# A change to a kernel

A Trainium2 kernel in Tile for eight cores. Each change is traced through the code before it is run; then its result is given, and at the end why.

## The inputs

From the reference program:

~~~python
D_MODEL = 1024
BATCH = 1
SEQ = 512
DEPTH = 2
CHUNK = 64
HEAD_DIM = 64
ROPE_THETA = 10000.0
EPS = 1e-6
NEG = -1e30
SWA_WINDOW = 128
SWA_CHUNKS = SWA_WINDOW // CHUNK
SWA_Q_HEADS = 8
SWA_KV_HEADS = 2
SWA_GROUP = SWA_Q_HEADS // SWA_KV_HEADS
SWA_WIDTH = SWA_Q_HEADS * HEAD_DIM
SWA_KV_WIDTH = SWA_KV_HEADS * HEAD_DIM
SSM_WIDTH = 256
SSM_GROUP_CH = 16
SSM_GROUPS = SSM_WIDTH // SSM_GROUP_CH
SSM_STATE = 64
SSM_DT_MIN = 1e-3
SSM_DT_MAX = 1e-1
FOX_HEADS = 4
FOX_WIDTH = FOX_HEADS * HEAD_DIM
FOX_BLOCK = 128
MIX_WIDTH = SWA_WIDTH + SSM_WIDTH + FOX_WIDTH
D_FF = 2816
IN_SIZES = (SWA_WIDTH, SWA_KV_WIDTH, SWA_KV_WIDTH, SSM_WIDTH, FOX_WIDTH, FOX_WIDTH, FOX_WIDTH, FOX_HEADS)
IN_WIDTH = sum(IN_SIZES)
IN_SPLITS = tuple(int(s) for s in np.cumsum(IN_SIZES)[:-1])
MIX_SPLITS = (SWA_WIDTH, SWA_WIDTH + SSM_WIDTH)
kernel_name = "hymba_swa_s5_fox_macaron_trunk"
~~~

The reference program's inputs, by name, type and shape, before any split over the cores:

~~~text
x: bfloat16 [1, 512, 1024]
norm_gains: bfloat16 [2, 6, 1024]
ffn1_gate: bfloat16 [2, 1024, 2816]
ffn1_up: bfloat16 [2, 1024, 2816]
ffn1_down: bfloat16 [2, 2816, 1024]
w_in: bfloat16 [2, 1024, 1796]
swa_sinks: bfloat16 [2, 8]
ssm_lambda_re: bfloat16 [2, 16, 64]
ssm_lambda_im: bfloat16 [2, 16, 64]
ssm_log_dt: bfloat16 [2, 16]
ssm_b_re: bfloat16 [2, 16, 64, 16]
ssm_b_im: bfloat16 [2, 16, 64, 16]
ssm_c_re: bfloat16 [2, 16, 16, 64]
ssm_c_im: bfloat16 [2, 16, 16, 64]
ssm_d: bfloat16 [2, 256]
ssm_glu_w: bfloat16 [2, 256, 256]
ssm_glu_b: bfloat16 [2, 256]
fox_f_bias: bfloat16 [2, 4]
mix_norm_gain: bfloat16 [2, 1024]
w_out: bfloat16 [2, 1024, 1024]
ffn2_gate: bfloat16 [2, 1024, 2816]
ffn2_up: bfloat16 [2, 1024, 2816]
ffn2_down: bfloat16 [2, 2816, 1024]
~~~

## The kernel

This version passes the check below. Parts that the changes do not touch are left out, as marked.

~~~python
import contextlib
import heapq
import math
import ml_dtypes
import numpy as np
from concourse import mybir
import concourse.bass as bass
BF = mybir.dt.bfloat16
F32 = mybir.dt.float32
AF = mybir.ActivationFunctionType
ALU = mybir.AluOpType
AX = mybir.AxisListType
W8 = ("core_a", "core_b", "hbm")
G8 = [list(range(8))]
EPS = 1e-6
NEG = -1e30
MAGIC = 12582912.0
DEPTH = 2
FT = (128, 128, 96)
class Tasks:
    HOP = 0.16
    def __init__(self, banks):
        self.free = {}
        self.now = 0.0
        self.heap = []
        self.n = 0
        self.wants = {}
        self.banks = banks
        self.bank_queue = []
    def spawn(self, gen, t=None):
        ev = Event()
        self._push(self.now if t is None else t, gen, ev)
        return ev
    def _push(self, t, gen, ev, late=0):
        self.n += 1
        heapq.heappush(self.heap, (t, late, self.n, gen, ev))
    def run(self):
        while self.heap:
            t, _, _, gen, ev = heapq.heappop(self.heap)
            self.now = t
            if gen in self.wants:
                f = self.free.get(self.wants[gen], 0.0)
                if f > t + 1e-6:
                    self._push(f, gen, ev, 1)
                    continue
                del self.wants[gen]
            try:
                y = next(gen)
            except StopIteration:
                ev.fire(self, t)
                continue
            if isinstance(y, Event):
                if y.time is None:
                    y.waiters.append((t, gen, ev))
                else:
                    self._push(max(t, y.time), gen, ev)
            elif y == "bank":
                if self.banks:
                    self.banks -= 1
                    self._push(t, gen, ev)
                else:
                    self.bank_queue.append((t, gen, ev))
            elif y == "free":
                if self.bank_queue:
                    t2, g2, e2 = self.bank_queue.pop(0)
                    self._push(max(t, t2), g2, e2)
                else:
                    self.banks += 1
                self._push(t, gen, ev)
            elif isinstance(y, str):
                self.wants[gen] = y
                self._push(t, gen, ev, 1)
            elif isinstance(y, Lock):
                if y.held:
                    y.queue.append((t, gen, ev))
                else:
                    y.held = True
                    self._push(t, gen, ev)
            else:
                for eng, dur in y:
                    if eng is not None:
                        t = max(t, self.free.get(eng, 0.0))
                        self.free[eng] = t + dur
                        t += self.HOP
                    t += dur
                self._push(t, gen, ev)
        assert not self.bank_queue
class Lock:
    def __init__(self):
        self.held = False
        self.queue = []
    def release(self, tasks):
        self.held = bool(self.queue)
        if self.queue:
            t, gen, ev = self.queue.pop(0)
            tasks._push(max(t, tasks.now), gen, ev)
class Event:
    def __init__(self):
        self.time = None
        self.waiters = []
    def fire(self, tasks, t):
        self.time = t
        for t2, gen, ev in self.waiters:
            tasks._push(max(t, t2), gen, ev)
def input_shard_spec():
    spec = {
# ... lines 107 to 150 left out
def kernel(tc, ins, outs):
# ... lines 152 to 158 left out
    with contextlib.ExitStack() as es:
# ... lines 160 to 162 left out
        ps = es.enter_context(tc.psum_pool(name="ps", bufs=1))
        tasks = Tasks(8)
        heavy = Lock()
        def bank(shape, dt=F32, name="bank"):
            return ps.tile(list(shape), dt, tag="bank", bufs=8, name=name)
        def wk(shape, dt, name, s, bufs=1):
            return work.tile(list(shape), dt, tag=f"{name}_{s}", name=name, bufs=bufs)
        def fl(t):
            return t[:].rearrange("p a b -> p (a b)")
        def r8(ap):
            return ap.rearrange("p (r f) -> p r f", r=8)
# ... lines 174 to 176 left out
        ident_t = const.tile([128, 128], BF, name="ident")
        pair_t = const.tile([128, 128], F32, name="pair")
        grow = const.tile([128, 128], BF, name="grow")
        h = [const.tile([128, 2, 128], F32, name=f"h{s}") for s in range(2)]
        hx = [work.tile([32, 1024], BF, tag=t_, name="hx") for t_ in ("Pf_x", "gst")]
        def load_x(s):
            nc.sync.dma_start(out=hx[s][:], in_=x[0, bass.ds(pid * 32 + s * 256, 32), :])
        grow2 = const.tile([24, 128], BF, name="grow2")
# ... lines 185 to 188 left out
        raw = const.tile([128, 5, 2], BF, name="ssm_raw")
# ... lines 190 to 196 left out
        ones_b = const.tile([128, 128], BF, name="ones_b")
        nc.vector.memset(ones_b[:], 1.0)
        negrow = const.tile([1, 64], BF, name="negrow")
        nc.vector.memset(negrow[:], NEG)
        mhalf = const.tile([128, 4], F32, name="mhalf")
        nc.vector.memset(mhalf[:], -0.5)
        epsv = const.tile([128, 3], F32, name="epsv")
        nc.vector.memset(epsv[:, 0:2], EPS)
        nc.vector.memset(epsv[:, 2:3], 16 * EPS)
        warm = const.tile([33, 4], F32, name="warm")[32:33, :]
        nc.scalar.activation(warm[:], mhalf[32:33, :], AF.Exp)
        ss = [const.tile([128, 4], F32, name=f"ss{s}") for s in range(2)]
        gT = const.tile([128, 96], F32, name="gT")
        gT2 = const.tile([128, 24], F32, name="gT2")
        hglub = const.tile([128, 4], F32, name="hglub")
        gmix = const.tile([128, 2, 8], F32, name="gmix")
        def prep_gains():
            yield "bank"
            gt_ps = bank([128, 96], BF, name="gt_ps")
            nc.tensor.transpose(gt_ps[:], grow[0:96, :], ident[0:96, 0:96])
            nc.vector.tensor_copy(gT[:], gt_ps[:])
            yield "free"
            yield [("pe", 0.1), ("dve", 0.2)]
        def load_gains2():
            nc.sync.dma_start(out=grow2[0:16, 0:64], in_=mg[:, 0:512].rearrange("l (r p) -> l r p", p=64))
            nc.sync.dma_start(out=grow2[0:8, 64:128], in_=mg[:, 768:1024].rearrange("l (r p) -> l r p", p=64))
            nc.sync.dma_start(out=grow2[16:20, :], in_=mg[:, 512:768].rearrange("l (k p) -> l k p", p=128))
            nc.sync.dma_start(out=grow2[20:24, :], in_=ins["ssm_glu_b"].rearrange("l (k p) -> l k p", p=128))
        def prep_gains2():
            yield "bank"
            gt_ps = bank([128, 24], BF, name="gt_ps")
            nc.tensor.transpose(gt_ps[:], grow2[:], ident[0:24, 0:24])
            nc.vector.tensor_copy(gT2[:], gt_ps[:])
            yield "free"
            nc.vector.tensor_scalar(hglub[:], gT2[:, 20:24], 0.5, None, ALU.mult)
            for l in range(2):
                nc.vector.tensor_copy(gmix[0:64, l, :], gT2[0:64, 8 * l:8 + 8 * l])
                nc.vector.tensor_copy(
                    gmix[64:128, l, :].rearrange("p (d t) -> p d t", t=2),
                    gT2[64:128, 4 * l:4 + 4 * l].unsqueeze(2).to_broadcast([64, 4, 2]),
                )
            yield [("pe", 0.1), ("dve", 0.2)]
        def gpre(l, i):
            return gT[:, (l * 6 + i) * 8:(l * 6 + i) * 8 + 8]
        last_loads = []
        load_after = []
        def load(free=False, **kw):
            d = nc.sync.dma_start(**kw)
            if not free:
                tc.add_manual_dep(
                    d.ins, load_after.pop() if load_after else last_loads[-2].ins.name,
                    mybir.DependencyInfo(mybir.DependencyClass.Sync, mybir.DependencyReason.DATA),
                    reason="few weight loads in flight",
                )
            last_loads.append(d)
        def load_gpost(l, i):
            gp = wp.tile([128, 2, 128], BF, name=f"gpost{l}{i}")
# ... lines 254 to 269 left out
        def load_ffn(l, f, free=False):
            w = {}
            for nm in ("gate", "up"):
                w[nm] = wp.tile([128, 8, 352], BF, name=f"w_{nm}{l}{f}")
            for k0, k1 in ((0, 3), (3, 6), (6, 8)):
                for nm in ("gate", "up"):
                    src = ins[f"{f}_{nm}"][l].rearrange("(k p) c -> p k c", p=128)
                    load(out=w[nm][:, k0:k1], in_=src[:, k0:k1], free=free)
            w["load_down"] = lambda: load_down(w, l, f)
            return w
        def load_down(w, l, f):
            wd = wp.tile([128, 3, 1024], BF, name=f"w_down{l}{f}")
            for t in range(3):
                m = FT[t]
                load(out=wd[0:m, t], in_=ins[f"{f}_down"][l, t * 128:t * 128 + m])
            w["down"] = wd
        def load_mix(l):
            w = {}
            wi = wp.tile([128, 8, 417], BF, name=f"w_in{l}")
# ... lines 289 to 302 left out
            glu = wp.tile([128, 2, 256], BF, name=f"glu{l}")
            load(out=glu[:], in_=ins["ssm_glu_w"][l].rearrange("(k p) d -> p k d", p=128))
            wo = wp.tile([128, 8, 1024], BF, name=f"w_out{l}")
# ... lines 306 to 311 left out
            wob = wp.tile([128, 2, 1024], BF, name=f"w_outb{l}")
# ... lines 313 to 319 left out
        def mix_state():
            w = {n: Event() for n in ("decay", "ssm", "swa", "fox")}
            w["KS"] = work.tile([64, 512], BF, name="KS")
            w["KF"] = work.tile([128, 512], BF, name="KF")
            w["V"] = work.tile([128, 4, 128], BF, name="V")
            w["Vsw"] = work.tile([128, 4, 64], BF, name="Vsw")
            w["lf"] = work.tile([128, 4], F32, name="lf")
            w["lft"] = work.tile([128, 1], F32, name="lft")
            w["gst"] = work.tile([128, 2, 512], BF, tag="gst", name="gst")
            nc.gpsimd.memset(w["KF"][64:128, :], 0.0)
            nc.gpsimd.memset(w["Vsw"][64:128, 0, :], 0.0)
            return w
        bb = const.tile([128, 2, 2, 16], BF, name="ssm_bb")
        cb = const.tile([32, 2, 2, 64], BF, name="ssm_cb")
        draw = const.tile([128, 2, 2], BF, name="draw")
        def load_ssm():
            q = nc.sync
            q.dma_start(out=raw[:, 3], in_=ins["swa_sinks"][:, 0].unsqueeze(0).to_broadcast([128, 2]))
            for j, nm in enumerate(("ssm_b_re", "ssm_b_im")):
                q.dma_start(out=bb[:, j], in_=ins[nm].rearrange("l g p c -> (g p) l c"))
            for j, nm in enumerate(("ssm_c_re", "ssm_c_im")):
                q.dma_start(out=cb[:, j], in_=ins[nm].rearrange("l g c p -> (g c) l p"))
            for b in range(4):
                q.dma_start(out=draw[b * 32:(b + 1) * 32, 0], in_=ins["ssm_d"].rearrange("l c -> c l"))
            q.dma_start(out=draw[:, 1], in_=ins["fox_f_bias"][:, 0].unsqueeze(0).to_broadcast([128, 2]))
        def ssm_tiles(l):
            return dict(
                tabA=const.tile([128, 2, 512], BF, name=f"tabA{l}"),
                tabB=const.tile([128, 2, 512], BF, name=f"tabB{l}"),
                mag=const.tile([128, 1], F32, name=f"mag{l}"),
                sc=const.tile([128, 16], F32, name=f"ssm_sc{l}"),
                bT=const.tile([128, 2, 128], BF, name=f"bT{l}"),
                cT=const.tile([128, 4, 32], BF, name=f"cT{l}"),
                dcol=const.tile([128, 2], F32, name=f"dcol{l}"),
                dd=const.tile([128, 32], BF, name=f"dd{l}"),
                sink=const.tile([128, 2], F32, name=f"sink{l}"),
            )
        LR, LI, DT, F, T0, T1, NR, NI, DEN, ZR, ZI = range(11)
        def ssm_angles():
            v = nc.vector
            ang = const.tile([128, DEPTH, 2, 48], F32, name="ssm_ang")
            rnd = const.tile([128, DEPTH, 2, 48], F32, name="ssm_rnd")
            for l in range(DEPTH):
                sc, mag = sps[l]["sc"], sps[l]["mag"]
                def c(i):
                    return sc[:, i:i + 1]
                v.tensor_scalar(c(LR), raw[:, 0, l:l + 1], -1e-4, None, ALU.min)
                v.tensor_copy(c(LI), raw[:, 1, l:l + 1])
                nc.scalar.activation(c(DT), raw[:, 2, l:l + 1], AF.Exp)
                nc.scalar.activation(mag[:], c(LR), AF.Exp, scale=c(DT))
                v.tensor_tensor(c(F), c(LI), c(DT), ALU.mult)
                yield [("dve", 0.4), ("act", 0.5)]
                v.tensor_scalar(c(F), c(F), 1.0 / (2 * math.pi), None, ALU.mult)
                v.tensor_scalar(c(T0), c(F), MAGIC, MAGIC, ALU.add, ALU.subtract)
                v.tensor_tensor(c(F), c(F), c(T0), ALU.subtract)
                yield [("dve", 0.3)]
                v.tensor_scalar(ang[:, l, 0], iota[:], c(F), 0.25, ALU.mult, ALU.add)
                v.tensor_scalar(ang[:, l, 1], iota[:], c(F), None, ALU.mult)
                yield [("dve", 0.2)]
            v.tensor_scalar(rnd[:], ang[:], MAGIC, MAGIC, ALU.add, ALU.subtract)
            v.tensor_tensor(ang[:], ang[:], rnd[:], ALU.subtract)
            yield [("dve", 0.5)]
            nc.scalar.activation(trig[:], ang[:], AF.Sin, scale=6.283185)
            yield [("act", 1.6)]
        def ssm_prep(l, sp):
            v = nc.vector
            dcol, sink, mag, tabA, tabB = sp["dcol"], sp["sink"], sp["mag"], sp["tabA"], sp["tabB"]
            sc = sp["sc"]
            def c(i):
                return sc[:, i:i + 1]
            tr = trig[:, l]
            ta = work.tile([128, 32, 16], F32, tag="Pf_x", name="ssm_ta")
            tb = work.tile([128, 32, 16], F32, tag="gst", name="ssm_tb")
            for j in range(2):
                for t, (a_, b_) in ((ta, (0, j)), (tb, (1, 1 - j))):
                    v.tensor_tensor(
                        t[:],
                        tr[:, a_, 0:32].unsqueeze(2).to_broadcast([128, 32, 16]),
                        tr[:, b_, 32:48].unsqueeze(1).to_broadcast([128, 32, 16]),
                        ALU.mult,
                    )
                    yield [("dve", 0.6)]
                v.tensor_tensor(
                    tabA[:, j].rearrange("p (a b) -> p a b", b=16), ta[:], tb[:], ALU.add if j else ALU.subtract
                )
                yield [("dve", 0.6)]
            v.tensor_scalar(tabB[:, 0], tabA[:, 1], -1.0, None, ALU.mult)
            yield [("dve", 0.2)]
            v.tensor_copy(tabB[:, 1], tabA[:, 0])
            yield [("dve", 0.2)]
            po = nc.vector
            po.tensor_tensor(c(NR), mag[:], tr[:, 0, 33:34], ALU.mult)
            po.tensor_tensor(c(NI), mag[:], tr[:, 1, 33:34], ALU.mult)
            po.tensor_tensor(c(T0), c(LR), c(LR), ALU.mult)
            yield [("dve", 0.25)]
            po.tensor_scalar(c(NR), c(NR), -1.0, None, ALU.add)
            po.tensor_tensor(c(T1), c(LI), c(LI), ALU.mult)
            po.tensor_tensor(c(DEN), c(T0), c(T1), ALU.add)
            yield [("dve", 0.25)]
            v.reciprocal(c(DEN), c(DEN))
            po.tensor_tensor(c(T0), c(NR), c(LR), ALU.mult)
            po.tensor_tensor(c(T1), c(NI), c(LI), ALU.mult)
            po.tensor_tensor(c(ZR), c(T0), c(T1), ALU.add)
            yield [("dve", 0.25)]
            po.tensor_tensor(c(T0), c(NR), c(LI), ALU.mult)
            po.tensor_tensor(c(T1), c(NI), c(LR), ALU.mult)
            po.tensor_tensor(c(ZI), c(T1), c(T0), ALU.subtract)
            yield [("dve", 0.25)]
            po.tensor_tensor(c(ZR), c(ZR), c(DEN), ALU.mult)
            po.tensor_tensor(c(ZI), c(ZI), c(DEN), ALU.mult)
            yield [("dve", 0.25)]
            bt = work.tile([128, 2, 16], F32, name="ssm_bt")
            bblk = work.tile([128, 2, 32], BF, name="ssm_bblk")
            bblk4 = work.tile([128, 2, 4, 32], BF, name="ssm_bblk4")
            nc.gpsimd.memset(bblk[:], 0.0)
            v.tensor_scalar(bt[:, 0], bb[:, 1, l], c(ZI), None, ALU.mult)
            v.tensor_scalar(bt[:, 1], bb[:, 0, l], c(ZI), None, ALU.mult)
            yield [("dve", 0.3)]
            for g in range(2):
                p = slice(g * 64, (g + 1) * 64)
                v.scalar_tensor_tensor(bblk[p, 0, g * 16:(g + 1) * 16], bb[p, 0, l], sc[p, ZR:ZR + 1], bt[p, 0], ALU.mult, ALU.subtract)
                v.scalar_tensor_tensor(bblk[p, 1, g * 16:(g + 1) * 16], bb[p, 1, l], sc[p, ZR:ZR + 1], bt[p, 1], ALU.mult, ALU.add)
            yield [("dve", 0.4)]
            v.tensor_copy(bblk4[:], bblk[:].unsqueeze(2).to_broadcast([128, 2, 4, 32]))
            yield [("dve", 0.2)]
            bT, cT = sp["bT"], sp["cT"]
            nc.gpsimd.memset(cT[:], 0.0)
            for j in range(2):
                yield "bank"
                pt = bank([128, 128], BF, name="bT_ps")
                nc.tensor.transpose(pt[:], bblk4[:, j].rearrange("p b c -> p (b c)"), ident)
                yield [("pe", 0.1)]
                v.tensor_copy(bT[:, j, :], pt[:])
                yield "free"
                yield "bank"
                pt = bank([64, 32], BF, name="cT_ps")
                nc.tensor.transpose(pt[:], cb[:, j, l, :], ident[0:32, 0:32])
                yield [("pe", 0.1)]
                for g in range(2):
                    cs = slice(g * 16, (g + 1) * 16)
                    p = slice(g * 64, (g + 1) * 64)
                    v.tensor_copy(cT[p, 2 * j, cs], pt[:, cs])
                    v.tensor_scalar(cT[p, 2 * j + 1, cs], pt[:, cs], -1.0, None, ALU.mult)
                yield "free"
                yield [("dve", 0.4)]
        def ssm_skip(l, sp):
            v = nc.vector
            dcol, sink = sp["dcol"], sp["sink"]
            v.tensor_copy(dcol[:], draw[:, :, l])
            sp["fb"] = dcol[:, 1:2]
            v.tensor_scalar(sp["dd"][:], same, dcol[:, 0:1], None, ALU.mult)
            v.tensor_copy(sink[:, 0:1], raw[:, 3, l:l + 1])
            v.tensor_scalar(sink[:, 1:2], raw[:, 3, l:l + 1], 8.0, None, ALU.mult)
            yield [("dve", 0.4)]
        def sum_h(s):
            junk = wk([128, 256], BF, "junk", "x", 2)
            nc.scalar.activation(junk[:], fl(h[s]), AF.Square, accum_out=ss[s][:, 3:4])
            yield [("act", 0.4)]
            nc.vector.tensor_scalar(ss[s][:, 3:4], ss[s][:, 3:4], 256 * EPS, None, ALU.add)
            yield [("dve", 0.07)]
        def first_norm(s):
            yield from sum_h(s)
            yield "bank"
            st = bank([128, 1], F32, name="st0")
            nc.tensor.matmul(st[:], pair, ss[s][:, 3:4], start=True, stop=True)
            yield [("pe", 0.1)]
            vv = wk([128, 1], F32, "v", s)
            nc.vector.tensor_copy(vv[:], st[:])
            yield "free"
            yield [("dve", 0.07)]
            r = wk([128, 1], F32, "r2", s)
            nc.gpsimd.tensor_tensor(r[:], vv[:], mhalf[:, 0:1], ALU.pow)
            yield [("pool", 0.5)]
            return r
        def post_norm(z, free_z, gp, scale, eps, s, last=False):
            junk = wk([128, 256], BF, "junk", "x", 2)
            nc.scalar.activation(junk[:], fl(z), AF.Square, accum_out=ss[s][:, 0:1])
            yield [("act", 0.36)]
            zg = wk([128, 256], F32, "zg", s)
            nc.vector.tensor_tensor(zg[:], fl(z), fl(gp), ALU.mult)
            if free_z:
                yield "free"
            yield "bank"
            st = bank([128, 4], F32, name="st")
            nc.tensor.matmul(st[:, 0:1], pair, ss[s][:, 0:1], start=True, stop=True)
            yield [("pe", 0.1)]
            vv = wk([128, 1], F32, "v", s)
            nc.vector.tensor_scalar(vv[:], st[:, 0:1], scale, eps, ALU.mult, ALU.add)
            yield [("dve", 0.07)]
            r = wk([128, 1], F32, "r", s)
            nc.gpsimd.tensor_tensor(r[:], vv[:], mhalf[:, 0:1], ALU.pow)
            if last:
                yield "free"
                yield [("pool", 0.5)]
                hb = wk([128, 2, 128], BF, "xn", s)
                nc.vector.scalar_tensor_tensor(fl(hb), zg[:], r[:], fl(h[s]), ALU.mult, ALU.add)
                yield [("dve", 0.35)]
                return hb
            junk2 = wk([128, 256], BF, "junk", "x", 2)
            nc.scalar.activation(junk2[:], zg[:], AF.Square, accum_out=ss[s][:, 2:3])
            junk3 = wk([128, 256], BF, "junk3", "x")
            nc.vector.tensor_tensor_reduce(junk3[:], zg[:], fl(h[s]), 2.0, 0.0, ALU.mult, ALU.add, ss[s][:, 1:2])
            yield [("act", 0.36)]
            nc.tensor.matmul(st[:, 1:4], pair, ss[s][:, 1:4], start=True, stop=True)
            yield [("pe", 0.1)]
            vv = wk([128, 5], F32, "v2", s)
            nc.scalar.copy(vv[:, 0:3], st[:, 1:4])
            yield "free"
            nc.vector.scalar_tensor_tensor(vv[:, 3:4], vv[:, 1:2], r[:], vv[:, 0:1], ALU.mult, ALU.add)
            nc.vector.scalar_tensor_tensor(vv[:, 4:5], vv[:, 3:4], r[:], vv[:, 2:3], ALU.mult, ALU.add)
            yield [("dve", 0.3)]
            r2 = wk([128, 1], F32, "r2", s)
            nc.gpsimd.tensor_tensor(r2[:], vv[:, 4:5], mhalf[:, 0:1], ALU.pow)
            nc.vector.scalar_tensor_tensor(fl(h[s]), zg[:], r[:], fl(h[s]), ALU.mult, ALU.add)
            yield [("pool", 0.5)]
            return r2
        def gather(r, g, s, first=False):
            xn = wk([128, 2, 128], BF, "xn", s)
            nc.vector.tensor_scalar(fl(xn), fl(h[s]), r[:], None, ALU.mult)
            yield [("dve", 0.25)]
            yield "bank"
            pT = bank([128, 2, 128], BF, name="pT")
            for j in range(2):
                nc.tensor.transpose(pT[:, j], xn[:, j], ident)
            yield [("pe", 0.25)]
            xT = wk([128, 8, 32], BF, "xT", s)
            made = nc.vector.tensor_tensor(
                xT[:].rearrange("p (q j) r -> p j q r", j=2), pT[:].rearrange("p j (q r) -> p j q r", q=4),
                g.rearrange("p (q j) -> p j q", j=2).unsqueeze(3).to_broadcast([128, 2, 4, 32]), ALU.mult,
            )
            yield "free"
            if first and s == 1:
                load_after.append(made.ins.name)
                load_rest()
            yield [("dve", 0.35)]
            e = wk([128, 8, 8, 32], BF, "big", s, 2)
            with tc.collective(replica_groups=G8, shared_outs=[e[:]], sems=1, stream=f"s{s}") as cc:
                cc.remote_dma_broadcast_einops(e[:], xT[:], remote_sem=cc.sems[0], repeat="R p k f -> S p R k f")
                cc.wait_inc(cc.sems[0], 16, acquire=[e[:]])
            if not first:
                tasks.spawn(sum_h(s))
            yield [(None, 2.9)]
            return e
        def ffn(e, w, s, last=False):
            hids = []
            dones = []
            yield heavy
            for t in range(3):
                m = FT[t]
                yield "bank"
                gu = bank([128, 2, 256], name="gu")
                for j, nm in enumerate(("gate", "up")):
                    for k in range(8):
                        if k % 4 == 0:
                            yield "pe"
                        nc.tensor.matmul(r8(gu[0:m, j]), w[nm][:, k, t * 128:t * 128 + m], e[:, :, k, :], start=k == 0, stop=k == 7)
                        if k % 4 == 3:
                            yield [("pe", 0.53), (None, -Tasks.HOP)]
                th = wk([128, 256], F32, "th", "x", 2)
                nc.scalar.activation(th[0:m], gu[0:m, 0], AF.Tanh, scale=0.5)
                hid = wk([128, 256], BF, f"hid{t}", s)
                def act(th=th, gu=gu, hid=hid, m=m):
                    yield [("act", 0.3)]
                    nc.vector.scalar_tensor_tensor(th[0:m], th[0:m], 1.0, gu[0:m, 0], ALU.add, ALU.mult)
                    yield [("dve", 0.35)]
                    nc.vector.tensor_tensor(hid[0:m], th[0:m], gu[0:m, 1], ALU.mult)
                    yield "free"
                    yield [("dve", 0.35)]
                done = tasks.spawn(act())
                dones.append(done)
                hids.append(hid)
            yield dones[1]
            zs = wk([128, 8, 8, 32], BF, "big", s, 2)
            zr = wk([128, 8, 8, 32], BF, "big", s, 2)
            zts = {}
            def down(dp, ts):
                if dp not in zts:
                    yield "bank"
                    zts[dp] = bank([128, 2, 256], name="zt")
                for t in ts:
                    yield "pe"
                    for d2 in range(2):
                        dt = (dp * 2 + d2) % 4 * 2 + dp // 2
                        m = FT[t]
                        nc.tensor.matmul(
                            zts[dp][:, d2], w["down"][0:m, t, dt * 128:(dt + 1) * 128], hids[t][0:m],
                            start=t == 0 and d2 == 0, stop=t == 2 and d2 == 1, skip_group_check=True,
                        )
                    yield [("pe", 0.265), (None, -Tasks.HOP)]
            yield from down(0, (0, 1))
            yield from down(1, (0, 1))
            yield done
            for dp in range(4):
                yield from down(dp, (2,) if dp < 2 else (0, 1, 2))
                zt = zts[dp]
                dst = zs[:, :, 2 * dp:2 * dp + 2, :]
                src = zt[:].rearrange("p d (r f) -> p r d f", r=8)
                def copy(dst=dst, src=src, dp=dp):
                    if dp % 2 == 0:
                        nc.scalar.copy(dst, src)
                        yield "free"
                        yield [("act", 0.5)]
                    else:
                        nc.vector.tensor_copy(dst, src)
                        yield "free"
                        yield [("dve", 0.6)]
                done = tasks.spawn(copy())
            heavy.release(tasks)
            yield done
            with tc.collective(replica_groups=G8, shared_outs=[zr[:]], sems=1, stream=f"s{s}") as cc:
                cc.remote_dma_broadcast_einops(zr[:], zs[:], remote_sem=cc.sems[0], rearrange="R p S k f -> S p R k f")
                cc.wait_inc(cc.sems[0], 16, acquire=[zr[:]])
            yield [(None, 2.9)]
            yield "bank"
            z = bank([128, 2, 128], F32, name="z")
            for g in range(2):
                for r in range(8):
                    nc.tensor.matmul(z[:, g], zr[:, r, 4 * g:4 * g + 4, :].rearrange("p k f -> p (k f)"), ident, start=r == 0, stop=r == 7)
            yield [("pe", 1.05)]
            return (yield from post_norm(z, True, w["gpost"], 4.0, 16 * EPS, s, last))
        def mixer(e, w, sp, st_, s):
            wi = w["in"]
            cols = slice(s * 256, (s + 1) * 256)
            KF, KS, V, Vsw, lf, gst = (st_[n] for n in ("KF", "KS", "V", "Vsw", "lf", "gst"))
            att = wk([128, 8, 32], BF, "att", s)
            attR = wk([128, 8, 32], BF, "attR", s)
            yR = wk([32, 8, 32], BF, "yR", s)
            ev = {n: Event() for n in ("decay", "v", "qkf")}
            def proj(dst, lo, n):
                for k in range(8):
                    if k % 4 == 0:
                        yield "pe"
                    nc.tensor.matmul(r8(dst), wi[:, k, lo:lo + n], e[:, :, k, :], start=k == 0, stop=k == 7)
                    if k == 3:
                        yield [("pe", 0.53), (None, -Tasks.HOP)]
                yield [("pe", 0.53)]
            def decay(pv):
                t = wk([128, 2], F32, "ft", s)
                nc.scalar.activation(t[:], pv[:, :, 128], AF.Abs, bias=sp["fb"])
                nc.scalar.activation(t[:], t[:], AF.Exp, scale=-1.0)
                xs = wk([128, 2], F32, "xs", s)
                nc.vector.tensor_scalar(xs[:], pv[:, :, 128], sp["fb"], 0.0, ALU.add, ALU.min)
                yield [("act", 0.4)]
                y = wk([128, 2], F32, "fy", s)
                nc.vector.tensor_scalar(y[:], t[:], LN[2], LN[1], ALU.mult, ALU.add)
                yield [("dve", 0.07)]
                nc.vector.tensor_tensor(y[:], y[:], t[:], ALU.mult)
                yield [("dve", 0.07)]
                nc.vector.scalar_tensor_tensor(y[:], y[:], LN[0], t[:], ALU.add, ALU.mult)
                yield [("dve", 0.07)]
                ey = wk([128, 2], F32, "fe", s)
                nc.scalar.activation(ey[:], y[:], AF.Exp, scale=-1.0)
                nc.vector.scalar_tensor_tensor(xs[:], y[:], -1.0, xs[:], ALU.add, ALU.subtract)
                yield [("act", 0.15)]
                nc.vector.scalar_tensor_tensor(t[:], t[:], 1.0, ey[:], ALU.add, ALU.mult)
                yield [("dve", 0.07)]
                l2 = slice(2 * s, 2 * s + 2)
                nc.vector.tensor_tensor(lf[:, l2], t[:], xs[:], ALU.add)
                yield [("dve", 0.07)]
                n = 2 + s
                if s == 0:
                    nc.gpsimd.tensor_tensor(st_["lft"][:], lf[:, 0:1], lf[:, 1:2], ALU.add)
                hl = wk([128, 2, 3], BF, "fhl", s)
                nc.vector.tensor_copy(hl[:, 0, 0:2], lf[:, l2])
                if s:
                    yield st_["decay"]
                    nc.vector.tensor_copy(hl[:, 0, 2:3], st_["lft"][:])
                    nc.vector.tensor_tensor(hl[:, 1, 2:3], st_["lft"][:], hl[:, 0, 2:3], ALU.subtract)
                nc.vector.tensor_tensor(hl[:, 1, 0:2], lf[:, l2], hl[:, 0, 0:2], ALU.subtract)
                yield [("dve", 0.2)]
                yield "bank"
                cs = bank([1, 256], name="cs")
                mm = [(0, cs[:], cum[:])]
                if s:
                    mm.append((2, cs[:], cum[:, 128:256].unsqueeze(1).to_broadcast([128, 2, 128])))
                mm.append((1, cs[:, 128:256], cum[:, 0:128]))
                for i_, (c_, o_, r_) in enumerate(mm):
                    for q in range(2):
                        nc.tensor.matmul(
                            o_, hl[:, q, c_:c_ + 1], r_, start=i_ == 0 and q == 0,
                            stop=i_ == len(mm) - 1 and q == 1, skip_group_check=True,
                        )
                yield [("pe", 0.26 * n)]
                nc.scalar.copy(KF[64:65, cols], cs[:])
                yield [("act", 0.26)]
                nc.vector.tensor_tensor(KF[96:97, cols], cs[:], KF[64:65, cols], ALU.subtract)
                yield "free"
                yield [("dve", 0.35)]
            def ssm(uT):
                if s:
                    yield st_["ssm"]
                yield "bank"
                pbu = bank([128, 2, 256], name="pbu")
                for j in range(2):
                    nc.tensor.matmul(pbu[:, j], sp["bT"][:, j, :], uT[:], start=True, stop=True)
                yield [("pe", 0.27)]
                bu = wk([128, 2, 256], BF, "bu", "x")
                if s:
                    yield "act"
                nc.scalar.copy(fl(bu), fl(pbu))
                yield "free"
                yield [("act", 0.5)]
                gin = wk([128, 2, 256], BF, "gin", "x")
                tabs = (sp["tabA"], sp["tabB"])
                def rotate(j, eng, name, dur):
                    pr = wk([128, 2, 256], BF, "pr", "x", 2)
                    eng.tensor_tensor(pr[:], bu[:], tabs[j][:, :, cols], ALU.mult)
                    eng.tensor_tensor(gin[:, j], pr[:, 0], pr[:, 1], ALU.add)
                    yield [(name, dur)]
                    init = 0.0 if s == 0 else gst[:, j, 255:256]
                    if s:
                        yield "dve"
                    nc.vector.tensor_tensor_scan(gst[:, j, cols], sp["mag"][:].to_broadcast([128, 256]), gin[:, j], init, ALU.mult, ALU.add)
                    yield [("dve", 0.6)]
                e_rot = tasks.spawn(rotate(1, nc.gpsimd, "pool", 1.7))
                yield from rotate(0, nc.vector, "dve", 0.6)
                yield e_rot
# ... lines 737 to 739 left out
                for j, tab in enumerate(tabs):
# ... lines 741 to 745 left out
                    for i in range(2):
                        nc.tensor.matmul(py[:], sp["cT"][:, 2 * j + i, :], pr[:, i, :], start=False, stop=j == 1 and i == 1)
                yield [("pe", 0.27)]
                ys = wk([32, 8, 32], BF, "ys", s)
# ... lines 750 to 753 left out
                if s == 0:
                    st_["ssm"].fire(tasks, tasks.now)
                yield [("act", 0.26)]
                with tc.collective(replica_groups=G8, shared_outs=[yR[:]], sems=1, stream=f"y{s}") as cc:
# ... lines 758 to 796 left out
            def swa(pab, qk):
# ... lines 798 to 809 left out
                QS = wk([64, 256], BF, "QS", "x")
# ... lines 811 to 818 left out
                S = bank([128, 2, 128], name="S")
# ... lines 820 to 837 left out
                P = wk([128, 2, 128], BF, "P", "x")
# ... lines 839 to 857 left out
                PT = wk([128, 2, 128], BF, "PT", "x")
# ... lines 859 to 876 left out
            def fox(QF):
# ... lines 878 to 928 left out
                        nc.tensor.matmul(oT[:], V[:, kk, 0:64], PTf[:, kk, :], start=kk == 0, stop=kk == i)
                    yield [("pe", 0.07 * (i + 1))]
                    if jj == 0:
                        if s:
                            yield "dve"
                        nc.vector.tensor_copy(fl(att)[64:128, 0:128], oT[:])
                        yield "free"
                        yield [("dve", 0.3)]
                    else:
                        if s:
                            yield "act"
                        nc.scalar.copy(fl(att)[64:128, 128:256], oT[:])
                        yield "free"
                        yield [("act", 0.25)]
                for jj in range(2):
                    ends.append(tasks.spawn(half(jj)))
                for x_ in ends:
                    yield x_
            sqb = wk([128, 2, 32], BF, "sqb", s)
            bg = wk([128, 2, 32], BF, "bg", s)
            yield heavy
            yield "bank"
            pv = bank([128, 2, 129], name="pv")
            for j in range(2):
                yield "pe"
                for k in range(8):
                    for b in range(4):
                        nc.tensor.matmul(pv[b * 32:(b + 1) * 32, j, :], e[:, 4 * j + b, k, :], wi[:, k, 256:385], start=k == 0, stop=k == 7)
                yield [("pe", 0.55), (None, -Tasks.HOP)]
            def keep_v():
                yield [(None, Tasks.HOP)]
                nc.scalar.copy(V[:, 2 * s:2 * s + 2], pv[:, :, 0:128])
                e_decay = tasks.spawn(decay(pv))
                e_decay.waiters.append((0.0, fire(ev["decay"]), Event()))
                if s == 0:
                    e_decay.waiters.append((0.0, fire(st_["decay"]), Event()))
                yield [("act", 0.3)]
                yield "free"
                nc.gpsimd.tensor_copy(Vsw[0:64, 2 * s:2 * s + 2], V[0:64, 2 * s:2 * s + 2, 64:128])
                lo = 1 if s == 0 else 2
                nc.gpsimd.tensor_copy(Vsw[64:128, lo:2 * s + 2], V[64:128, lo - 1:2 * s + 1, 64:128])
                yield [("pool", 0.6)]
            e_v = tasks.spawn(keep_v())
            e_v.waiters.append((0.0, fire(ev["v"]), Event()))
            yield "bank"
            pc = bank([128, 256], name="pc")
            yield "pe"
            for k in range(2):
                for b in range(4):
                    nc.tensor.matmul(r8(pc[b * 32:(b + 1) * 32]), wi[:, 2 * b + k, 385:417], e[:, :, 2 * b + k, :], start=k == 0, stop=k == 1)
            yield [("pe", 0.27)]
            uT = wk([128, 256], BF, "uT", s)
            nc.scalar.copy(uT[:], pc[:])
            yield "free"
            e_ssm = tasks.spawn(ssm(uT), tasks.now + 0.35)
            yield "bank"
            pb = bank([128, 256], name="pb")
            yield from proj(pb[:], 128, 128)
            QF = wk([128, 256], BF, "QF", s)
            nc.gpsimd.memset(QF[64:128, :], 0.0)
            nc.gpsimd.memset(QF[64:65, :], 1.0)
            nc.gpsimd.memset(QF[96:97, :], 1.0)
            nc.scalar.copy(QF[0:64, :], pb[0:64, :])
            nc.scalar.copy(KF[0:64, cols], pb[64:128, :])
            yield "free"
            e_fox = tasks.spawn(fox(QF))
            if s == 0:
                e_fox.waiters.append((0.0, fire(st_["fox"]), Event()))
            yield "bank"
            pab = bank([128, 2, 256], name="pab")
            yield from proj(pab[:, 0], 0, 128)
            qk = wk([128, 256], BF, "qk", s)
            nc.scalar.copy(qk[:], pab[:, 0])
            e_swa = tasks.spawn(swa(pab, qk), tasks.now + 0.4)
            if s == 0:
                e_swa.waiters.append((0.0, fire(st_["swa"]), Event()))
            heavy.release(tasks)
            yield e_fox
            yield e_swa
            with tc.collective(replica_groups=G8, shared_outs=[attR[:]], sems=1, stream=f"s{s}") as cc:
                cc.remote_dma_broadcast_einops(attR[:], att[:], remote_sem=cc.sems[0], rearrange="R p S f -> S p R f")
                cc.wait_inc(cc.sems[0], 16, acquire=[attR[:]])
            yield [(None, 1.6)]
            sqa = wk([128, 8, 32], BF, "sqa", s)
            nc.scalar.activation(sqa[:], attR[:], AF.Square)
            ag = wk([128, 8, 32], BF, "ag", s)
            nc.vector.tensor_tensor(ag[:], attR[:], w["gmix"].unsqueeze(2).to_broadcast([128, 8, 32]), ALU.mult)
            yield [("dve", 0.35)]
            yield "bank"
            yield "bank"
            pa_, pc_ = (bank([128, 2, 128], name="po") for _ in range(2))
            def q4(ap):
                return ap.rearrange("p (q g d) -> p q g d", g=2, q=4)
            for r in range(8):
                for q in range(4):
                    nc.tensor.matmul(pa_[q * 32:(q + 1) * 32], ag[0:64, r, :], q4(w["out"][0:64, r])[:, q], start=r == 0, stop=r == 7)
                    if r % 2 == 0:
                        nc.tensor.matmul(pc_[q * 32:(q + 1) * 32], ag[64:128, r, :], q4(w["out"][64:128, r // 2])[:, q], start=r == 0, stop=r == 6)
                if r % 4 == 3:
                    yield [("pe", 0.8), (None, -Tasks.HOP)]
            yield e_ssm
            yield "bank"
            st = bank([128, 4], F32, name="mst")
            for r in range(8):
                for q in range(4):
                    nc.tensor.matmul(st[q * 32:(q + 1) * 32, 0:2], sqa[:, r, :], ind[:, 0:2] if r % 2 == 0 else ind[:, 2:4], start=r == 0, stop=r == 7)
            for kt in range(2):
                for q in range(4):
                    nc.tensor.matmul(st[q * 32:(q + 1) * 32, 2:3], sqb[:, kt, :], ind[:, 4:5], start=kt == 0, stop=kt == 1)
            yield [("pe", 0.5)]
            rr = wk([128, 3], F32, "rr", s)
            nc.vector.tensor_tensor(rr[:], st[:, 0:3], epsv[:], ALU.add)
            yield "free"
            rp = wk([128, 3], F32, "rp", s)
            nc.gpsimd.tensor_tensor(rp[:], rr[:], mhalf[:, 0:3], ALU.pow)
            yield "bank"
            pb_ = bank([128, 2, 128], name="po")
            for kt in range(2):
                for q in range(4):
                    nc.tensor.matmul(pb_[q * 32:(q + 1) * 32], bg[:, kt, :], q4(w["outb"][:, kt])[:, q], start=kt == 0, stop=kt == 1)
            yield [("pe", 0.27), (None, 0.8)]
            m1 = wk([128, 2, 128], F32, "m1", s)
            nc.scalar.activation(fl(m1), fl(pa_), AF.Copy, scale=rp[:, 0:1])
            yield "free"
            yield [("act", 0.35)]
            nc.vector.scalar_tensor_tensor(fl(m1), fl(pc_), rp[:, 1:2], fl(m1), ALU.mult, ALU.add)
            yield "free"
            yield [("dve", 0.35)]
            nc.vector.scalar_tensor_tensor(fl(m1), fl(pb_), rp[:, 2:3], fl(m1), ALU.mult, ALU.add)
            yield "free"
            yield [("dve", 0.35)]
            return (yield from post_norm(m1, False, w["gpost"], 1.0, EPS, s))
        def fl3(ap):
            return ap.rearrange("p a b -> p (a b)")
        def fire(event):
            event.fire(tasks, tasks.now)
            return
            yield
        tb = const.tile([128, bf_np.shape[1]], BF, name="tb")
        cos, sin = tb[:, 0:512], tb[:, 512:1024]
        perm = tb[:, 1024:1152]
        causal = tb[:, 1152:1280]
        restack = tb[:, 1280:1792].rearrange("p (r m) -> p r m", r=4)
        ind = tb[:, 1792:1800]
        cum = tb[:, 1800:2056]
        same = tb[:, 2056:2088]
        LN = (0.98745183, -0.40840113, 0.11463015)
        W = [[], []]
        W[0].append(load_ffn(0, "ffn1", True))
        def load_rest():
            W[0][0]["load_down"]()
            load_ssm()
            load_gains2()
            load(out=tb[:], in_=bf_dram[:, :])
            for l in range(DEPTH):
                if l:
                    W[l].append(load_ffn(l, "ffn1"))
                    W[l][-1]["load_down"]()
                W[l].append(load_mix(l))
                W[l].append(load_ffn(l, "ffn2"))
                W[l][-1]["load_down"]()
            for l in range(DEPTH):
                for w, g in zip(W[l], gposts[l]):
                    w["gpost"] = g
        gposts = [[], []]
        builds = []
        for l in range(DEPTH):
            for j, i in enumerate((1, 3, 5)):
                g, b = load_gpost(l, i)
                gposts[l].append(g)
                builds.append(b)
        iota = const.tile([128, 48], F32, name="iota")
        nc.gpsimd.iota(iota[:, 0:32], [[16, 32]], base=0, channel_multiplier=0, allow_small_or_imprecise_dtypes=True)
        nc.gpsimd.iota(iota[:, 32:48], [[1, 16]], base=0, channel_multiplier=0, allow_small_or_imprecise_dtypes=True)
        trig = const.tile([128, DEPTH, 2, 48], F32, name="trig")
        sps = [ssm_tiles(l) for l in range(DEPTH)]
        state = []
        def prep():
            yield from builds[0]()
            start = tasks.now
            yield from plain(part0)
            yield [(None, max(start + 11.0 - tasks.now, 0))]
            yield from prep_gains2()
            yield from plain(ssm_skip(0, sps[0]))
            yield from builds[1]()
            prep_done.fire(tasks, tasks.now)
            yield mixed
            yield from builds[2]()
            yield from plain(part1)
            yield from plain(ssm_skip(1, sps[1]))
            for b in builds[3:]:
                yield from b()
        def plain(part):
            for y in part:
                yield y
                if isinstance(y, list):
                    yield "dve"
        mixed = Event()
        part0, part1 = (ssm_prep(l, sps[l]) for l in range(DEPTH))
        prep_done = Event()
        states = {}
        def stream(s):
            for q in range(4):
                cp = nc.vector.tensor_copy if q % 2 else nc.scalar.copy
                cp(h[s][q * 32:(q + 1) * 32], hx[s][:].rearrange("r (q g d) -> r q g d", g=2, q=4)[:, q])
            yield [("act", 0.5)]
            r = yield from first_norm(s)
            e = yield from gather(r, gpre(0, 0), s, True)
            if s == 0:
                tasks.spawn(prep())
            for l in range(DEPTH):
                while len(W[l]) < 3:
                    yield [(None, 0.1)]
                w1, wm, w2 = W[l]
                r = yield from ffn(e, w1, s)
                e = yield from gather(r, gpre(l, 2), s)
                yield prep_done
                if l not in states:
                    states[l] = mix_state()
                r = yield from mixer(e, wm, sps[l], states[l], s)
                if s == 1 and l == 0:
                    mixed.fire(tasks, tasks.now)
                e = yield from gather(r, gpre(l, 4), s)
                r = yield from ffn(e, w2, s, l + 1 == DEPTH)
                if l + 1 < DEPTH:
                    e = yield from gather(r, gpre(l + 1, 0), s)
                else:
                    hb = r
                    oe = wk([128, 8, 2, 128], BF, "big", s, 2)
                    with tc.collective(replica_groups=G8, shared_outs=[oe[:]], sems=1, stream=f"s{s}") as cc:
                        cc.remote_dma_broadcast_einops(oe[:], hb[:], remote_sem=cc.sems[0], repeat="R p g d -> S p R g d")
                        cc.wait_inc(cc.sems[0], 16, acquire=[oe[:]])
                    ov = out[0, s * 256:(s + 1) * 256].rearrange("(r w) (q f) -> q w r f", r=8, q=4)
                    for q in range(4):
                        eng = nc.sync if s == 0 or q % 2 == 0 else nc.scalar
                        eng.dma_start(out=ov[q], in_=oe[q * 32:(q + 1) * 32].rearrange("p r g d -> p r (g d)"))
        E = mybir.EngineType
        with tc.manual_schedule(engines={E.PE, E.Activation, E.DVE}):
            tasks.spawn(prep_gains(), 2.5)
            tasks.spawn(stream(0), 1.0)
            tasks.spawn(stream(1), 3.0)
            tasks.spawn(ssm_angles(), 3.2)
            tasks.run()
~~~

## The check

Each version is built for the chip and then run in the instruction-level simulator with its race detector on. The run must end, and the outputs must be finite and agree with the reference within bounds. A version can fail by a data race, a semaphore race, a deadlock, NaN or inf, wrong values, a read of memory that it has not written, or a refusal by the build. The simulator fills memory that was never written with NaN and refuses most reads of bytes that still belong to an earlier tile. Tile gives a tile its slot at its first write; tiles of one tag take their slots in the order in which the code first writes them, while other ready work may be reordered; a deadlock over slots is found when the kernel is built.

## Change 1, to the kernel above

~~~diff
--- before.py
+++ after.py
@@ -548,6 +548,8 @@
                 g.rearrange("p (q j) -> p j q", j=2).unsqueeze(3).to_broadcast([128, 2, 4, 32]), ALU.mult,
             )
             yield "free"
+            if first and s == 0:
+                angles.append(tasks.spawn(ssm_angles()))
             if first and s == 1:
                 load_after.append(made.ins.name)
                 load_rest()
@@ -1106,6 +1108,7 @@
         def prep():
             yield from builds[0]()
             start = tasks.now
+            yield angles[0]
             yield from plain(part0)
             yield [(None, max(start + 11.0 - tasks.now, 0))]
             yield from prep_gains2()
@@ -1126,6 +1129,7 @@
         mixed = Event()
         part0, part1 = (ssm_prep(l, sps[l]) for l in range(DEPTH))
         prep_done = Event()
+        angles = []
         states = {}
         def stream(s):
             for q in range(4):
@@ -1167,5 +1171,4 @@
             tasks.spawn(prep_gains(), 2.5)
             tasks.spawn(stream(0), 1.0)
             tasks.spawn(stream(1), 3.0)
-            tasks.spawn(ssm_angles(), 3.2)
             tasks.run()
~~~

### Trace

1. Hunks in order.
 - `gather`: with `first and s == 0`, after `yield "free"`, `angles.append(tasks.spawn(ssm_angles()))`. The generator touches `raw`, `iota`, `sc`, `mag`, `ssm_ang`, `ssm_rnd`, `trig`. It takes no bank.
 - `prep`: `yield angles[0]` between `start = tasks.now` and part0.
 - New list `angles = []` next to `prep_done`.
 - The spawn of `ssm_angles()` at 3.2 is removed. No semaphore, shape, tag or index changes.

2. Name and call count. `gather` is defined above `angles = []`; is the list bound when used? The generators only execute in `tasks.run()`, after that line. `gather(..., s, True)` is called once per stream, before the layer loop; all later calls leave `first=False`. So exactly one generator is spawned, and `ssm_ang` and `ssm_rnd` are allocated once, as before.

3. Does `angles[0]` exist when `prep` asks? `stream(0)` runs `e = yield from gather(r, gpre(0, 0), s, True)`, and only then `tasks.spawn(prep())`. The append lies inside that gather. The list has one entry, so no IndexError arises.

4. Event mechanics. `spawn` returns `ev`; on StopIteration `ev.fire(self, t)` sets the time and pushes the waiters. In `run`, an unfired Event appends the waiter and a fired one pushes at `max(t, y.time)`. Both cases resume `prep`. `ssm_angles` yields only duration lists, so nothing can hold it; the task level has no cycle.

5. Sources of `ssm_angles` at its later emission. `iota` is filled by two `gpsimd.iota` calls before `tasks.run()`. `raw[:, 0..2]` is loaded in lines left out. The old emission at 3.2 preceded `load_rest`: stream 1 starts at 3.0 and needs 0.5 for its copies, then 0.4, 0.07, 0.1, 0.07 and 0.5 before its gather. Of `raw`, `load_ssm` in `load_rest` writes only `raw[:, 3]`. Moving the reads later cannot place them ahead of their writers.

6. Readers of the results. `ssm_prep` reads `trig[:, l]`, `mag` and `sc` columns LR, LI. First trip, l=0: `yield angles[0]` stands before `plain(part0)`, so the Sin into all of `trig` is emitted first. Last trip, l=1: part1 follows `yield mixed`, later still. Column T0 is reused as scratch by both generators, but both layers in `ssm_angles` finish before part0 emits. `builds[0]` runs before the wait; its body is left out, though its call takes no angle object and belongs to `load_gpost`. Mixer reads of `mag` follow `yield prep_done`. This order is now explicit rather than by simulated time.

7. Queue order under `manual_schedule`. PE, ACT and DVE keep emission order. Could an angle instruction block the made instruction of stream 1, which the weight loads await? The angle Exp and DVE steps depend only on `raw`, `iota` and each other. Their cross waits go to earlier emissions: for l=0 `mag` uses DT from the same ACT, and F uses DT. The final Sin waits for the DVE subtraction emitted before it. Nothing waits on `load_rest`, so the loop through `load_after` cannot form.

8. Same-engine dependencies such as F written and then read: the Trainium skill's VectorE page warns that the per-op DRAIN does not make a same-engine read-after-write safe. Tile generates the dependencies for these tile accesses, and the bodies are unchanged.

9. Shared slots. `ssm_ta` and `ssm_tb` take tags Pf_x and gst after `hx`. Stream 0 copies at 1.0 and stream 1 at 3.0; `prep` only starts after gather 0's 2.9, and now later. `mix_state` takes gst after `prep_done`, hence after part0. The order of first writes remains hx, tb, gst.

10. Later `prep`. The angles cost about 1.4 per layer plus 0.5 and 1.6, with hops between 5 and 6.5. `prep` may therefore reach part0 a few units later; `max(start + 11.0 - tasks.now, 0)` clips at 0, so no negative delay results. part0 reads `bb` and `cb` from `load_ssm`, and moving it later only helps.

11. Banks. Prep holds one bank at a time and never asks for another while holding it. Both streams hold nothing at `yield prep_done`. Mixers may start closer together, but `heavy` and the `st_` events still order stream 1 behind stream 0. The `swa` and `fox` bodies are left out; the printed lines show no new hold.

12. Weighing: no fault was reached. The riskiest access is part0's read of `trig`, closed by `yield angles[0]`. Residual risk is the altered interleaving in unseen mixer parts. The forecast is a pass.

Verdict before the run: it passes the check (chance of passing: 92 in 100).

### Result

The version passed the check.

## Why change 1 passed

A near version read memory that it had not written, or went out of bounds:

~~~text
concourse.bass_interp.WorkerFailure: Worker process crashed during simulation: 1 (exit code 1), 2 (exit code 1), 3 (exit code 1), 4 (exit code 1), 5 (exit code 1), 6 (exit code 1), 8 (exit code 1)
Worker 1 raised RuntimeError: Attempt to read data for sbuf tensor trig_165 (id: 39) accessed memory that's uninitialized
(The other workers' errors are in this exception's `raised`, and on stderr.)
~~~

From that version to this one:

~~~diff
--- before.py
+++ after.py
@@ -550,5 +550,5 @@
             yield "free"
             if first and s == 0:
-                tasks.spawn(ssm_angles())
+                angles.append(tasks.spawn(ssm_angles()))
             if first and s == 1:
                 load_after.append(made.ins.name)
@@ -1109,4 +1109,5 @@
             yield from builds[0]()
             start = tasks.now
+            yield angles[0]
             yield from plain(part0)
             yield [(None, max(start + 11.0 - tasks.now, 0))]
@@ -1129,4 +1130,5 @@
         part0, part1 = (ssm_prep(l, sps[l]) for l in range(DEPTH))
         prep_done = Event()
+        angles = []
         states = {}
         def stream(s):
~~~

The place that could most easily break is `tr = trig[:, l]` in `ssm_prep`. `trig` has one writer, the Sin in `ssm_angles`, emitted after every yield of that generator but the last. Counted from the new spawn, those earlier yields come to 3.3 of duration plus 9 hops of 0.16, so the Sin is emitted about 4.74 later if no engine is busy. `prep` is spawned only 3.41 after the same point: 0.35 plus a hop, then `yield [(None, 2.9)]`. Apart from `builds[0]`, whose body is left out, nothing else delays part0.

The near version spawned `ssm_angles()` at the same place but did not wait. Its run stopped at "Attempt to read data for sbuf tensor trig_165 (id: 39) accessed memory that's uninitialized". The reading instruction is not named; part0's multiplies are the likely one.

The rule comes from the code: `Tasks` emits instructions in task order, and a read emitted before its writer has no writer to depend on. `yield angles[0]` holds `prep` until the generator ends, so the Sin is emitted before part0, and Tile then orders the read behind it. The passing kernel had no such line; its earlier spawn at 3.2 protected it through the scheduler's simulated times alone.

The trace in hindsight. Step 6 decided it: `yield angles[0]` stands before `plain(part0)`, so all of `trig` is written first. Steps 3 and 4 support it by showing that the event exists and fires.

Step 7 is false as worded: "Nothing waits on `load_rest`". Streams poll `while len(W[l]) < 3`, and `load_rest` fills those lists; what holds is that `ssm_angles` does not need it. Step 9's "and now later" is wrong for the start of `prep`: its spawn keeps its place after gather 0, and part0 moves later. The slot order that step concludes still holds.

Steps 6 and 11 touched left-out bodies (`builds[0]`, `swa`, `fox`). The pass settles for this build the open doubt of step 12 about altered interleaving; it settles nothing about a chip.

To carry over. When a generator that emits a buffer's only writes is spawned at another point, check that each task emitting a read waits on that generator's event, rather than trusting that simulated delays put the write first.
